# A change to a kernel

A Trainium2 kernel in raw Bass. Each change is traced through the code before it is run; then its result is given, and at the end why.

## The inputs

From the reference program:

~~~python
D_MODEL = 1024
BATCH = 1
SEQ = 1024
DEPTH = 2
DEC_BATCH = 8
DEC_SEQ = 16
PAST_LEN = 256
CHUNK = 64
QBLOCK = 128
RMS_EPS = 1e-6
NEG_BIG = -1e30
RWKV_HEADS = 8
RWKV_HEAD_DIM = 64
RWKV_WIDTH = RWKV_HEADS * RWKV_HEAD_DIM
DECAY_LORA = 64
AAA_LORA = 64
RWKV_SHIFT_WIDTH = 3 * RWKV_WIDTH + DECAY_LORA + AAA_LORA
GN_EPS = 64e-5
MLA_HEADS = 8
MLA_NOPE = 64
MLA_ROPE = 32
MLA_V = 64
MLA_Q_LORA = 384
MLA_KV_LORA = 256
MLA_WIDTH = MLA_HEADS * MLA_V
ROPE_THETA = 10000.0
SB_HEADS = 8
SB_HEAD_DIM = 64
SB_WIDTH = SB_HEADS * SB_HEAD_DIM
N_BRANCH = 3
IN_SIZES = (RWKV_SHIFT_WIDTH, RWKV_WIDTH, MLA_Q_LORA, MLA_KV_LORA, MLA_ROPE, MLA_WIDTH,
            SB_WIDTH, SB_WIDTH, SB_WIDTH, SB_WIDTH, N_BRANCH * D_MODEL)
D_IN = (RWKV_SHIFT_WIDTH + RWKV_WIDTH + MLA_Q_LORA + MLA_KV_LORA + MLA_ROPE + MLA_WIDTH
        + 4 * SB_WIDTH + N_BRANCH * D_MODEL)
RWKV_SIZES = (RWKV_WIDTH, RWKV_WIDTH, RWKV_WIDTH, DECAY_LORA, AAA_LORA)
~~~

The reference program's inputs, by name, type and shape:

~~~text
x_prompt: float32 [1, 1024, 1024]
x_sample: float32 [8, 16, 1024]
state_rwkv_wkv: float32 [2, 8, 8, 64, 64]
state_rwkv_shift: float32 [2, 8, 1, 1664]
cache_mla_ckv: float32 [2, 8, 256, 256]
cache_mla_krope: float32 [2, 8, 256, 32]
cache_sb_k: float32 [2, 8, 256, 8, 64]
cache_sb_v: float32 [2, 8, 256, 8, 64]
c_prompt: float32 [1, 1024]
c_sample: float32 [8, 1024]
w_ada: float32 [2, 1024, 3072]
b_ada: float32 [2, 3072]
norm_g: float32 [2, 1024]
w_in: float32 [2, 1024, 8480]
rwkv_mu: float32 [2, 1664]
rwkv_w0: float32 [2, 512]
rwkv_w_up: float32 [2, 64, 512]
rwkv_a0: float32 [2, 512]
rwkv_a_up: float32 [2, 64, 512]
rwkv_k_k: float32 [2, 512]
rwkv_k_a: float32 [2, 512]
rwkv_r_k: float32 [2, 512]
rwkv_gn_g: float32 [2, 512]
rwkv_gn_b: float32 [2, 512]
w_br_rwkv: float32 [2, 512, 1024]
mla_q_norm: float32 [2, 384]
mla_w_uq: float32 [2, 384, 768]
mla_kv_norm: float32 [2, 256]
mla_w_ukv: float32 [2, 256, 1024]
mla_qn_nope: float32 [2, 64]
mla_qn_rope: float32 [2, 32]
mla_kn_nope: float32 [2, 64]
mla_kn_rope: float32 [2, 32]
w_br_mla: float32 [2, 512, 1024]
w_br_sb: float32 [2, 512, 1024]
w_out: float32 [2, 1024, 1024]
~~~

## The kernel

This version passes the check below. Parts that the changes do not touch are left out, as marked.

~~~python
from contextlib import ExitStack, contextmanager
from dataclasses import dataclass
import numpy as np
import concourse.bass as bass
from concourse import mybir
ALU = mybir.AluOpType
ACT = mybir.ActivationFunctionType
AX = mybir.AxisListType
F32 = mybir.dt.float32
P = 128
D = 1024
KD = D // P
L = 2
TP = 1024
NB = 8
TS = 16
# ... lines 17 to 20 left out
TG = 384
NTG = T // TG
# ... lines 23 to 25 left out
QL, KVL, RP = 384, 256, 32
QK = 96
SK = PAST + TS
LAYERS = L
# ... lines 30 to 47 left out
def shape_constants():
# ... lines 49 to 66 left out
    first = np.where(t < TP, t % 64 == 0, (t - TP) % TS == 0)
# ... lines 68 to 80 left out
class InOrder:
    def __init__(self, eng, own):
        self.eng, self.own, self.n = eng, own, {}
    def __call__(self, ins, sem=None):
        sem = self.own if sem is None else sem
        self.n[sem.num] = self.n.get(sem.num, 0) + 1
        ins.then_inc(sem, 1)
# ... lines 88 to 94 stand in the diff
        self.k += 1
        sems = []
        for n in names:
            if self.first is None:
                sems.append(nc.alloc_semaphore(f"{n}_{self.k}"))
                self.first = sems[0].num
            else:
                sems.append(nc.alloc_semaphore(f"{n}_{self.k}", num=self.first + self.room * ((self.k + 1) % 2) + len(sems)))
        lo, hi = sems[0].num, sems[-1].num
        assert hi - lo == len(sems) - 1 < self.room
        with ExitStack() as ctx:
            def sb(name, shape, dt=F32):
                return ctx.enter_context(nc.sbuf_tensor(f"{name}_{self.k}", shape, dt))
# ... lines 108 to 116 left out
def build(nc, A, O, only=None):
    with ExitStack() as ctx:
        def sbt(name, shape, dt=F32):
            return ctx.enter_context(nc.sbuf_tensor(name, shape, dt))
        S = Stages(nc)
        y_tail = nc.alloc_semaphore("y_tail_stored")
        ps = ctx.enter_context(nc.psum_tensor("banks", [P, 8, 512], F32))
        hT = sbt("hT", [P, KD, T])
        cst = sbt("constants", [P, CONST_RESIDENT])
        ahead = sbt("weights_ahead", [P, 2 * (QL + KVL + RP)])
# ... lines 127 to 129 left out
                return A["consts"][:, a:a + w]
            return cst[:, a:a + w]
# ... lines 132 to 137 stand in the diff
            c, th = sb("c", [NC, D]), sb("c_tanh", [NC, D])
            @block.sync
# ... lines 140 to 152 left out
                    last = nc.tensor.transpose(ps[:, 0, k * NC:(k + 1) * NC], c[:, P * k:P * k + P], con("ident")[0:NC, 0:NC])
                last.then_inc(cT_ready, 1)
            @block.vector
            def _(dve):
# ... lines 157 to 162 left out
                nc.vector.tensor_copy(cT[:, :, 0:NC], ps[:, 0, 0:KD * NC].rearrange("p (k c) -> p k c", c=NC))
        for l in range(LAYERS):
            x_in = x_rows(A["x_prompt"], A["x_sample"]) if l == 0 else x_rows(O["y_prompt"], O["y_sample"])
            with ExitStack() as early:
                def keep(name, shape):
# ... lines 168 to 175 stand in the diff
                merge(nc, S, A, l, ps, con, hT, yg, gates, x_in, x_out, wg0, wgs0)
        nc.gpsimd.sem_clear(range(y_tail.num, y_tail.num + 1))
NC = 1 + NB
@dataclass
class EarlyTiles:
# ... lines 181 to 183 left out
    wl: object
    sh: object
# ... lines 186 to 192 stand in the diff
    names = ("b_loaded", "bg_loaded", "gates_stored", "w0_loaded", "w1_loaded", "w2_loaded", "w3_loaded", "x0_loaded", "x1_loaded", "x2_loaded", "lora_loaded", "shift_loaded", "first_loaded",
             "mod_used", "mod_added", "modT_ready", "modT_copied", "roots_done", "rstd_done", "xn_done", "x_turned", "turned_copied",
             "dve_scaled", "act_scaled", "new_scaled", "gate_ready", "gate_added", "rows_ready", "rows_copied", "projected", "evacuated", "shifted", "vec", "act_own")
    with S.stage(*names) as (block, sb, (b_loaded, bg_loaded, gates_stored, w0_loaded, w1_loaded, w2_loaded, w3_loaded, x0_loaded, x1_loaded, x2_loaded, lora_loaded, shift_loaded, first_loaded,
                                         mod_used, mod_added, modT_ready, modT_copied, roots_done, rstd_done, xn_done, x_turned, turned_copied,
                                         dve_scaled, act_scaled, new_scaled, gate_ready, gate_added, rows_ready, rows_copied, projected, evacuated, shifted, vec, act_own)):
        w_loaded, x_loaded = (w0_loaded, w1_loaded, w2_loaded, w3_loaded), (x0_loaded, x1_loaded, x2_loaded)
        X = sb("x_rows", [P, NT, D])
        w = [sb(f"w_ada{i}", [P, 2 * D]) for i in range(4)]
        w_lora, pad, d, mu = sb("w_lora_in", [P, KD, P]), sb("lora_padded", [P, PADW]), sb("lora_difference", [P, T]), sb("lora_mu", [P, 1])
        mod, bada = sb("mod", [P, 512]), sb("b_ada", [P, 512])
# ... lines 204 to 207 left out
        junk = sb("squares", [P, D])
        ss = sb("sum_squares", [P, NT])
        xn = [sb(f"xn{i}", [P, D]) for i in range(2)]
        @block.sync
        def _(sp):
            def load_w(k):
                if k >= 4:
                    sp.wait_ge(mod_used, k - 3)
                sp.dma_start(w[k % 4][:, :], A["w_ada"][l, k, :, 0:2 * D]).then_inc(w_loaded[k % 4], 16)
# ... lines 217 to 233 stand in the diff
            sp.wait_ge(rows_copied, 4)
            sp.dma_start(gates, gate[:, :, :]).then_inc(gates_stored, 16)
# ... lines 236 to 238 left out
        def _(pe):
            def lora(n):
# ... lines 241 to 246 left out
                for x in range(KD):
# ... lines 248 to 250 left out
                    last = mm(ps[:, 2 + n, 0:TG], w_lora[:, k, :], hT[:, k, c], start=(x == 0), stop=(x == KD - 1))
                last.then_inc(projected, 1)
            for k in range(KD):
                for i in MOD_TILES.get(k, ()):
                    pe.wait_ge(xn_done, i + 1)
                    if i >= 2:
                        pe.wait_ge(turned_copied, i - 1)
# ... lines 258 to 278 stand in the diff
            for j in range(4):
                sel = con("selp") if j < 2 else con("sels")
# ... lines 281 to 286 left out
        def _(act):
            own = InOrder(act, act_own)
            for q in range(3):
# ... lines 290 to 292 left out
                ACTE.activation(ss[:, 3 * q:3 * q + 3], ss[:, 3 * q:3 * q + 3], ACT.Sqrt, scale=1.0 / D, bias=con("eps")[:, 0:1]).then_inc(roots_done, 1)
# ... lines 294 to 300 left out
            for k in range(KD // 2, KD):
                ACTE.activation(hT[:, k, 0:TP], hT[:, k, 0:TP], ACT.Identity, scale=scaleT[:, k, 0:1], bias=shiftT[:, k, 0:1]).then_inc(act_scaled, 1)
# ... lines 303 to 324 left out
        def _(dve):
            own = InOrder(dve, vec)
            def tile(i):
                dve.wait_ge(x_turned, i + 1)
                for half in range(2):
                    last = V.tensor_copy(hT[:, 4 * half:4 * half + 4, P * i:P * i + P], ps[:, 4 + 2 * (i % 2) + half, :].rearrange("p (k n) -> p k n", k=4))
                own(last, turned_copied)
            own(V.memset(pad[:, 0:1], 0.0))
            for q in range(3):
                dve.wait_ge(roots_done, q + 1)
# ... lines 335 to 343 stand in the diff
                V.tensor_copy(shiftT[:, 4 * q:4 * q + 4, :], turned[:, q])
            for q in range(2):
                ins = V.scalar_tensor_tensor(scaleT[:, 4 * q:4 * q + 4, :], turned[:, 2 + q], 1.0, g[:, 4 * q:4 * q + 4].unsqueeze(2).broadcast_to([P, 4, NC]), ALU.add, ALU.mult)
            own(ins, modT_copied)
            for k in range(KD // 2):
                V.tensor_scalar(hT[:, k, 0:TP], hT[:, k, 0:TP], scaleT[:, k, 0:1], shiftT[:, k, 0:1], ALU.mult, ALU.add).then_inc(dve_scaled, 1)
            new = hT[:, :, TP:T].rearrange("p k (b t) -> p k b t", t=TS)
# ... lines 351 to 366 left out
            own(V.scalar_tensor_tensor(by_seq(E.lora), by_seq(d), mu[:, 0:1], new_pad[:, :, 1:], ALU.mult, ALU.add), shifted)
            V.tensor_copy(E.ends[:, 0:1], pad[:, TP:TP + 1])
            own(V.tensor_copy(E.ends[:, 1:], seqs(pad[:, 1 + TP:PADW])[:, :, TS]))
def pad_parts(g):
    a = TG * g
    if a + TG <= TP:
        return [(slice(0, TG), None, slice(1 + a, 1 + a + TG))]
# ... lines 374 to 380 stand in the diff
        R = RwkvTiles(
            RW=[keep(f"a_r_and_w{i}", [P, NT, 6, 64]) for i in range(2)], WS=keep("w_sample", [P, P]), BK=keep("k_and_b", [P, NT, 4, 64]), vT=keep("v_transposed", [P, T]),
            bonus=[keep(f"bonus{i}", [P, T]) for i in range(2)], zs=[keep(f"silu_z{i}", [P, T]) for i in range(2)],
# ... lines 384 to 394 stand in the diff
class RwkvTiles:
    y_tail: object
# ... lines 397 to 416 left out
def load_first(sp, A, l, con, R, h, nx, sem, tails=0, store_tail=None):
    n = 0
    if nx is not None:
# ... lines 420 to 424 left out
        if tails:
            sp.wait_ge(R.y_tail, tails)
# ... lines 427 to 429 left out
        for j in range(3):
            sp.dma_start(R.sh[:, j, :], A["shift0"][l, 4 * j + nx], allow_slow_non_contiguous=True).then_inc(sem, 16)
            n += 16
    else:
        for i in range(2):
            sp.dma_start(R.w[i][:, :, :], A["w_cols"][l, G_ZB + i]).then_inc(sem, 16)
# ... lines 436 to 438 left out
    if h is not None:
        sp.dma_start(R.S0[:, :], A["state0"][l, h]).then_inc(sem, 16)
# ... lines 441 to 453 left out
def rwkv_solve(nc, S, A, l, ps, con, yg, T_, h, nx, tails):
    ident = con("ident")
    V, mm = nc.vector, nc.tensor.matmul
# ... lines 457 to 460 left out
    with S.stage(*names) as (block, sb, (rows_ready, rows_copied, scores_ready, sc_masked, masked, akv_ready, akv_copied, power_ready, power_copied,
# ... lines 462 to 473 left out
        tail, before = h >= 1, h - 1
# ... lines 475 to 478 left out
        def _(sp):
            def store_tail():
                sp.wait_ge(tail_gated, 1)
                sp.dma_start(yg[0, before, :, tail_cols], T_.kT[:, tail_cols]).then_inc(T_.y_tail, 16)
            sp.wait_ge(first_loaded, load_first(sp, A, l, con, T_, h, nx, first_loaded, tails, store_tail if tail else None))
            if nx is None:
                sp.wait_ge(T_.y_tail, tails)
# ... lines 486 to 505 left out
        def _(pe):
# ... lines 507 to 561 left out
            def turn(i, k):
# ... lines 563 to 599 left out
                else:
# ... lines 601 to 603 left out
                    nc.tensor.transpose(ps[:, 2, 0:P], WP[i % 2][:, :], ident).then_inc(w_ready, 1)
# ... lines 605 to 775 left out
FILL = [(kind, g) for g in range(NTG) for kind in ("lw", "la")] + [(kind, g) for kind in ("k", "r", "ss", "v", "bs", "z") for g in range(NTG)]
# ... lines 777 to 781 left out
Y_GROUPS = ((NPT, NT), (0, 3), (3, 6), (6, NPT))
def fill_chunk(n):
# ... lines 784 to 786 left out
        chunk += 1
        end -= FILL_MID + FILL_ENDS[chunk] if chunk < NCK else end
# ... lines 789 to 814 stand in the diff
            fill_bank = [x % 6 for x in range(len(FILL))]
        turn_of = [fill_bank[:x].count(b) for x, b in enumerate(fill_bank)]
        lead, mid, ends = (FILL_LEAD, FILL_MID, FILL_ENDS) if prep else (GATE_LEAD, GATE_MID, (GATE_END,) * NCK)
        behind = 5 if prep else 2
        w = R.w
        t = [sb(f"temp{j}", [P, T]) for j in range(3)]
        kT, rT, aT = R.kT, sb("r_shifted", [P, T]), sb("a_gate", [P, T])
        if prep:
            wl, sh = R.wl, R.sh
# ... lines 824 to 831 left out
        if scan:
            RW, TM, SI, SS, Z = R.RW[h % 2], R.TM, R.SI, R.SS, R.Z
            Y = Z
            ST = sb("state", [P, P])
            S0 = R.S0
            SN = R.S0
            SD = sb("state_decayed", [P, P])
            U = sb("u_rows_sample", [P, P])
            wide = [sb(f"by_sequence{i}", [P, NB, 64]) for i in range(4)]
            y0 = sb("y_from_state", [P, P])
# ... lines 842 to 847 stand in the diff
            return slice(TG * g, TG * g + TG)
        turn_bank = (7, 7) if prep else (0, 1)
        def fill_dst(n):
            return ps[:, fill_bank[n], 0:TG]
        def released(eng, kind, g):
            n = FILL_AT[kind, g]
            eng.wait_ge(free[fill_bank[n]], turn_of[n] + 1)
        @block.sync
        def _(sp):
# ... lines 857 to 862 stand in the diff
            def store_ends(x, kind):
                j = mu_of[kind]
                sp.wait_ge(shifted, x + 1)
                sp.dma_start(O["shift_p"][l, 4 * j + nx], last_rows[:, j, 0:1]).then_inc(shift_stored, 16)
                sp.dma_start(O["shift_s"][l, 4 * j + nx], last_rows[:, j, 1:]).then_inc(shift_stored, 16)
            def store_y(q, sem):
                sp.wait_ge(y_gated, q + 1)
                sp.dma_start(yg[0, h, :, span(q)], out[:, span(q)]).then_inc(sem, 16)
            if prep:
                sp.wait_ge(fill_ready, FILL_AT["k", 2] + 1)
                sp.dma_start(w[0][:, :, :], A["w_cols"][l, G_V + nx]).then_inc(w0_loaded, 16)
                sp.wait_ge(fill_ready, FILL_AT["r", 2] + 1)
                sp.dma_start(w[1][:, :, :], A["w_cols"][l, G_ZA + nx]).then_inc(w1_loaded, 16)
# ... lines 876 to 885 stand in the diff
                if not prep:
                    for i in range(2):
                        sp.wait_ge(g_made, NTG * (i + 1))
                        sp.dma_start(zg[i], t[i][:, :]).then_inc(g_stored, 16)
                sp.wait_ge(y_stored, 32)
                sp.wait_ge(s_scaled, NCK + 2)
                for hh in range(2):
                    hc = slice(64 * hh, 64 * hh + 64)
                    sp.dma_start(O["wkv_p"][l, h, hc], ST[hc, hc]).then_inc(state_out, 16)
                if prep:
                    sp.wait_ge(shift_stored, 96)
                else:
# ... lines 898 to 905 stand in the diff
            else:
                sp.wait_ge(ends_stored, 32)
                sp.wait_ge(shift_stored, 96)
        @block.gpsimd
        def _(pool):
            G = nc.gpsimd
            if not scan:
                G.memset(R.SS[:, :, :], 0.0)
            if scan:
                pool.wait_ge(z_sigmoid, 1)
                G.tensor_tensor(R.zs[h % 2][:, :], R.zs[h % 2][:, :], t[2][:, :], ALU.mult).then_inc(z_gated, 1)
            for n in range(NCK):
                if scan and n + 1 < NCK:
                    pool.wait_ge(s_scaled, n + 3)
                    G.tensor_tensor(SD[:, :], ST[:, :], R.pend[h % 2][:, n + 1:n + 2].broadcast_to([P, P]), ALU.mult).then_inc(sd_made, 1)
# ... lines 921 to 926 left out
        def _(pe):
            mm = nc.tensor.matmul
            place = [0, 0]
            def fill(count):
                while count > 0 and place[0] < len(fills):
                    n, k = place
                    kind, g = fills[n]
                    c, dst = cols(g % NTG), fill_dst(n)
                    if k == 0:
# ... lines 936 to 943 stand in the diff
                            pe.wait_ge(w1_loaded, 16)
                        if kind == "ss" and g == 0:
# ... lines 946 to 948 left out
                    if kind == "lw":
                        last = mm(dst, wl[0:64, :], R.lora[0:64, c], start=True, stop=True)
                    elif kind == "la":
# ... lines 952 to 960 left out
                    if place[1] == (FILL_SIZE[n] if prep else KD):
# ... lines 962 to 965 left out
                return
            def turns(q, bank, at=0):
# ... lines 968 to 973 stand in the diff
            for hh, hc in enumerate(HALVES):
                last = mm(ps[:, 6 + hh, :], rows_of(RW[hc], i, 3), S0[hc, :], start=True, stop=True)
# ... lines 976 to 978 left out
            if prep:
# ... lines 980 to 983 left out
            for hh in range(2):
# ... lines 985 to 990 stand in the diff
                mm(ps[hc, 4, :], TM[:, i, 0, hc], wide[hh][:, :, :].rearrange("p b n -> p (b n)"), start=True, stop=False, skip_group_check=True)
            for hh, hc in enumerate(HALVES):
                mm(ps[hc, 4, :], TM[:, i, 1, hc], wide[2 + hh][:, :, :].rearrange("p b n -> p (b n)"), start=False, stop=False, skip_group_check=True)
# ... lines 994 to 999 stand in the diff
                if prep and n == 3:
# ... lines 1001 to 1009 left out
                for hh in range(2):
                    hc = slice(64 * hh, 64 * hh + 64)
# ... lines 1012 to 1029 stand in the diff
                pe.wait_ge(y_normed, 4)
                turns(3, 4)
        @block.scalar
        def _(act):
            own = InOrder(act, act_own)
            def evacuate(n):
                kind, g = fills[n]
                c, src = cols(g % NTG), fill_dst(n)
# ... lines 1038 to 1040 left out
                if kind == "g":
                    ACTE.activation(t[g // NTG][:, c], src, ACT.Sigmoid).then_inc(g_sigmoid, 1)
                    return
                if kind == "lw":
                    ACTE.activation(t[0][:, c], src, ACT.Sigmoid, bias=par[:, W0C:W0C + 1]).then_inc(free[fill_bank[n]], 1)
                elif kind == "la":
                    ACTE.activation(aT[:, c], src, ACT.Sigmoid, bias=par[:, A0:A0 + 1]).then_inc(free[fill_bank[n]], 1)
                elif kind == "z":
                    ACTE.activation(R.zs[nx % 2][:, c], src, ACT.Copy).then_inc(free[fill_bank[n]], 1)
                elif kind == "bs":
                    if g == 0:
                        act.wait_ge(r_done, 1)
                    ACTE.activation(rT[:, c], src, ACT.Copy).then_inc(free[fill_bank[n]], 1)
                else:
# ... lines 1055 to 1065 left out
                    ACTE.activation(raw_of[kind][:, c], src, ACT.Copy).then_inc(free[fill_bank[n]], 1)
            ACTE.preload_act_table_set("sigmoid_and_others")
            if scan:
                ACTE.activation(t[2][:, :], R.zs[h % 2][:, :], ACT.Sigmoid).then_inc(z_sigmoid, 1)
            for n in range(-1, NCK + 1):
# ... lines 1071 to 1075 left out
                if prep:
# ... lines 1077 to 1089 left out
                    if n == 2:
                        act.wait_ge(shifted, 1)
                        if scan:
                            act.wait_ge(z_gated, 1)
# ... lines 1094 to 1104 left out
                for q in range(4 if scan else 0):
# ... lines 1106 to 1108 left out
                    act.wait_ge(stat_in, q + 1)
                    own(ACTE.activation(sg, sg, ACT.Ln, scale=1.0 / 64, bias=con("eps")[:, 1:2]))
                    ACTE.activation(sg, sg, ACT.Exp, scale=-0.5).then_inc(stat_out, 1)
# ... lines 1112 to 1114 left out
        def _(dve):
# ... lines 1116 to 1125 left out
            def group(q):
                first, end = Y_GROUPS[q]
# ... lines 1128 to 1147 left out
            def norm(q):
                Yg, sg, m = group(q)
                dve.wait_ge(stat_out, q + 1)
                own(V.tensor_tensor(Yg, Yg, sg.unsqueeze(2).broadcast_to([P, m, 64]), ALU.mult), y_normed)
            def gate(q, bank, at=0):
                c = span(q)
                dve.wait_ge(y_turned, q + 1)
# ... lines 1155 to 1182 left out
            def latent_gates(n):
                for q in range(len(fills)):
                    if not prep and chunk_of(q) == n:
                        dve.wait_ge(g_sigmoid, q + 1)
                        c = cols(q % NTG)
                        V.tensor_tensor(t[q // NTG][:, c], t[q // NTG][:, c], fill_dst(q), ALU.mult).then_inc(g_made, 1)
            for n in range(NCK + 1):
                if n == 0:
                    latent_gates(-1)
                if scan and n < NCK:
# ... lines 1193 to 1199 left out
                    if n == 13 and not prep:
                        squares(2)
                    dve.wait_ge(s_ready, n + 2)
                    if n >= 1:
                        dve.wait_ge(sd_made, n)
                    for hh in range(2):
                        hc = slice(64 * hh, 64 * hh + 64)
# ... lines 1207 to 1212 stand in the diff
                        released(dve, "lw", 2)
                        own(V.tensor_tensor_scan(t[1][:, :], kT[:, :], t[0][:, :], 0.0, ALU.mult, ALU.add))
# ... lines 1215 to 1220 left out
                    for g in range(NTG):
                        if fill_chunk(FILL_AT["ss", g]) == n:
                            dve.wait_ge(fill_ready, FILL_AT["ss", g] + 1)
                            own(V.tensor_scalar(t[0][:, cols(g)], fill_dst(FILL_AT["ss", g]), 1e-24, None, ALU.max), maxed if g == NTG - 1 else None)
                            V.engine_nop().then_inc(free[fill_bank[FILL_AT["ss", g]]], 1)
# ... lines 1226 to 1263 left out
                if scan and n == (11 if prep else 10):
                    dve.wait_ge(z_gated, 1)
# ... lines 1266 to 1270 left out
def latent_attention(nc, S, A, O, l, ps, con, hT, yg, zg, ahead):
    ident = con("ident")
    V, mm = nc.vector, nc.tensor.matmul
    NL = QL + KVL + RP
    with ExitStack() as ctx:
# ... lines 1276 to 1282 left out
        with S.stage(*names) as (block, sb, (wa_loaded, wb_loaded, wc_loaded, ahead_loaded, loaded, cached_loaded, wz0_loaded, wz1_loaded, wr_loaded, z_ready, z_sigmoid, z_made,
# ... lines 1284 to 1308 left out
            def _(sp):
# ... lines 1310 to 1320 left out
                for i in range(NT):
                    sp.wait_ge(normed, i + 1)
                    sp.dma_start(O["ckv"][l, P * i:P * i + P, :], lat[i % 2][:, QL:QL + KVL]).then_inc((stored0, stored1)[i % 2], 16)
                sp.dma_start(ahead[:, 0:4 * P].rearrange("p (k n) -> p k n", k=2), A["w_ukv"][l, 0]).then_inc(ahead_loaded, 16)
                sp.dma_start(ahead[:, 4 * P:7 * P].rearrange("p (k n) -> p k n", k=3), A["w_uq"][l, 0, :, :, 0:P]).then_inc(ahead_loaded, 16)
                sp.wait_ge(kr_done, 1)
                sp.dma_start(O["kropeT"][l], kr[:, :]).then_inc(kr_stored, 16)
# ... lines 1328 to 1330 left out
                sp.wait_ge(ahead_loaded, 32)
                sp.wait_ge(cached_loaded, 16)
            @block.tensor
            def _(pe):
# ... lines 1335 to 1343 left out
                def turn(i):
# ... lines 1345 to 1351 left out
                    nc.tensor.transpose(ps[0:RP, 5, 2 * P:3 * P], lat[i % 2][:, QL + KVL:NL], ident).then_inc(turned, 1)
# ... lines 1353 to 1482 left out
def latent_pairs(nc, S, A, O, l, ps, con, latT, cqT, qr, zs, yg, zg, ahead):
    ident = con("ident")
    V, mm, Copy = nc.vector, nc.tensor.matmul, ACT.Copy
# ... lines 1486 to 1535 left out
    with S.stage(*names) as (block, sb, (once_loaded, par_loaded, ahead_loaded, w0_loaded, w1_loaded, qa_loaded, qb_loaded, gate0_loaded, gate1_loaded,
# ... lines 1537 to 1540 left out
        w_loaded, gate_loaded, y_stored = (w0_loaded, w1_loaded), (gate0_loaded, gate1_loaded), (y0_stored, y1_stored, y2_stored)
# ... lines 1542 to 1545 left out
        E = [sb(f"exponentials{i}", [P, TP]) for i in range(3)]
# ... lines 1547 to 1574 left out
        def _(sp):
            def weights(h):
# ... lines 1577 to 1581 left out
                if h == 2:
                    sp.dma_start(ahead[:, 0:KD * P].rearrange("p (k n) -> p k n", k=KD), A["w_cols"][l, G_SQ]).then_inc(ahead_loaded, 16)
                sp.dma_start(wkv[h][:, :, :], A["w_ukv"][l, h]).then_inc(w_loaded[h % 2], 16)
                sp.dma_start(wq[h][:, :, :], A["w_uq"][l, h, :, :, 0:P]).then_inc(w_loaded[h % 2], 16)
# ... lines 1586 to 1594 left out
            def gate(h):
                sp.dma_start(ZS[h][:, :], zg[h]).then_inc(gate_loaded[h], 16)
            def store(h, part):
# ... lines 1598 to 1601 left out
                sp.dma_start(yg[1, h, :, c], OT[:, c]).then_inc(y_stored[part], 16)
            sp.dma_start(par[:, :], A["lat_par"][l]).then_inc(par_loaded, 16)
            for hh in range(2):
                sp.dma_start(K[hh][64:QK, T:ROWS], A["krT"][l]).then_inc(once_loaded, 16)
                sp.dma_start(K[hh][64:QK, 0:T], O["kropeT"][l]).then_inc(once_loaded, 16)
# ... lines 1607 to 1620 left out
            for part in range(3):
                sp.wait_ge(y_stored[part], 16 * HP)
            sp.wait_ge(ahead_loaded, 16)
# ... lines 1624 to 1650 left out
        def _(pe):
            def begin(n):
                kind, h, p, step = fills[n]
                if kind == "norm" and p == LA_PREP[0] and h >= 1:
                    pe.wait_ge(w_loaded[h % 2], 32 * ((h + 1) // 2))
# ... lines 1656 to 1776 left out
        def _(act):
# ... lines 1778 to 1802 left out
            def exps(u):
# ... lines 1804 to 1808 left out
                do(E[u % 3][:, 0:width(u)], sbank(u)[:, 0:width(u)], ACT.Exp, bias=mx[:, u:u + 1], scale=scale, accum_out=rsum[:, u:u + 1]).then_inc(exps_done, 1)
# ... lines 1810 to 1819 left out
            def rows(u):
# ... lines 1821 to 1825 left out
                if h >= 1 and kind == "s":
                    act.wait_ge(y_stored[2], 16 * h)
                elif h >= 1 and i in (5, 2):
                    act.wait_ge(y_stored[i // 3], 16 * h)
# ... lines 1830 to 1908 left out
def stick_breaking(nc, S, A, O, l, ps, con, hT, yg, ahead, wg0, wgs0):
    ident = con("ident")
    V, Copy, mm = nc.vector, ACT.Copy, nc.tensor.matmul
    NU, NK = len(SB_UNITS), PAST + P
    OUT, FB = 6, 7
# ... lines 1914 to 1922 left out
        own = range(9 + 12 * h, min(21 + 12 * h, len(bank)))
# ... lines 1924 to 1935 left out
    before = [sum(groups(x) for x in range(u)) for u in range(len(units) + 1)]
# ... lines 1937 to 1941 left out
    with S.stage(*names) as (block, sb, (w0_loaded, w1_loaded, w2_loaded, kc_loaded, vc_loaded, fill_ready, free4, free5, free7, zeroed, spread,
                                         gate_made, z_ready, taken, weighed, turned, turned_copied, o_ready, o_copied, gated,
                                         kv_stored0, kv_stored1, y_stored0, y_stored1, wg_loaded, wg_sums, vec)):
        w_loaded, free = (w0_loaded, w1_loaded, w2_loaded), {4: free4, 5: free5, FB: free7}
        kv_stored, y_stored = (kv_stored0, kv_stored1), (y_stored0, y_stored1)
# ... lines 1947 to 1970 left out
        def _(sp):
            def load(kind, h):
# ... lines 1973 to 1975 left out
                if n >= 4:
                    sp.wait_ge(fill_ready, NTG * (n - 2))
                sp.dma_start(w_of[n][:, :, :], A["w_cols"][l, column[kind] + h]).then_inc(w_loaded[n % 3], 16)
# ... lines 1979 to 1990 left out
            def store_keys(h):
# ... lines 1992 to 1994 left out
                sp.dma_start(O["sbkT"][l, h], K[h % 2][:, :]).then_inc(kv_stored[h % 2], 16)
            def store_values(h):
# ... lines 1997 to 1999 left out
                sp.dma_start(O["sbv"][l].rearrange("(i p) (h n) -> h p i n", p=P, n=P)[h], VR[h % 2][:, :, :]).then_inc(kv_stored[h % 2], 16)
            def store_rows(h, part):
# ... lines 2002 to 2005 left out
                sp.dma_start(yg[2, h, :, c], OT[h % 2][:, c]).then_inc(y_stored[h % 2], 16)
# ... lines 2007 to 2034 left out
            for i in range(2):
                sp.wait_ge(kv_stored[i], 32 * HP // 2)
                sp.wait_ge(y_stored[i], 48 * HP // 2)
        @block.gpsimd
        def _(pool):
# ... lines 2040 to 2054 left out
            for h in range(HP):
# ... lines 2056 to 2059 left out
                for j in range(NPT + 1):
                    c = tile_cols(h, j)
                    pool.wait_ge(o_copied, (NPT + 1) * h + j + 1)
                    pool.wait_ge(gate_made, NTG * (h + 1))
# ... lines 2064 to 2067 left out
        def _(pe):
            def fill(n):
                kind, h = pieces[n // NTG]
                g, wn = n % NTG, n // NTG
                if wn >= 1:
                    pe.wait_ge(w_loaded[wn % 3], 16 * ((wn + 2) // 3))
# ... lines 2074 to 2160 left out
        def _(act):
            copy = nc.scalar.activation
            def evacuate(n):
# ... lines 2164 to 2182 left out
                else:
                    if h >= 1:
                        act.wait_ge(gate_made, NTG * (h - 1) + g + 1)
# ... lines 2186 to 2207 left out
            def rows(u):
# ... lines 2209 to 2213 left out
                if kind == "s" and h >= 2:
                    act.wait_ge(y_stored[h % 2], 48 * (h // 2))
# ... lines 2216 to 2247 left out
def quarter_sums(eng, own, w, s, half, sem=None):
# ... lines 2249 to 2253 left out
def merge(nc, S, A, l, ps, con, hT, yg, gates, x_in, x_out, wg0, wgs0):
    V, mm = nc.vector, nc.tensor.matmul
# ... lines 2256 to 2258 left out
    with S.stage(*names) as (block, sb, (y0_loaded, y1_loaded, wg0_loaded, wg1_loaded, wb0_loaded, wb1_loaded, gate_sums, branch_sums, y_sums, h_sums,
# ... lines 2260 to 2294 left out
        def _(sp):
            for u, (tp, b, m) in enumerate(units):
# ... lines 2297 to 2304 left out
                if u == 0:
                    sp.dma_start(Y[0][:, :, :], yg[0, :, :, 0:THALF].rearrange("h p t -> p h t")).then_inc(y_loaded[0], 16)
# ... lines 2307 to 2559 left out
def lay_out(i):
# ... lines 2561 to 2579 left out
    vec = [i["rwkv_mu"][:, W0 * j:W0 * j + W0] for j in range(3)]
# ... lines 2581 to 2604 left out
OUT_SHAPES = {
# ... lines 2606 to 2622 left out
def kernel(**inputs):
# ... lines 2624 to 2627 left out
    A = {n: nc.dram_tensor("in_" + n, v.shape, F32, kind="ExternalInput").ap() for n, v in arrays.items()}
    O = {n: nc.dram_tensor("out_" + n, s, F32, kind="ExternalOutput").ap() for n, s in OUT_SHAPES.items()}
# ... lines 2630 to 2632 left out
~~~

## The check

Each version is built for the chip and then run in the instruction-level simulator with its race detector on. The run must end, and the outputs must be finite and agree with the reference within bounds. A version can fail by a data race, a semaphore race, a deadlock, NaN or inf, wrong values, a read of memory that it has not written, or a refusal by the build. The simulator fills memory that was never written with NaN and refuses most reads of bytes that still belong to an earlier tile. The race detector takes semaphore waits and drains, with what follows from them, as order. Queue order serves between TensorE's matmuls and transposes, except in the row-tile case below; on another engine it does not order a compute instruction's write after an earlier compute instruction's read, whatever the distance. It also counts as data races, when nothing orders them, two engines on one PSUM bank and 32-partition quadrant, reads included; two matmuls from different row tiles of one tiling mode into one bank and quadrant; and two Pool instructions in which different Q7 cores both read or both write the same 16 partitions, the cores being counted from each operand's start partition. A wait on an engine's compute instruction covers its earlier compute instructions. Most reads of SBUF or PSUM bytes last written under another tensor's name are refused, padding included.

## Change 1, to the kernel above

~~~diff
--- before.py
+++ after.py
@@ -88,7 +88,7 @@
         self.eng.wait_ge(sem, self.n[sem.num])
 class Stages:
     def __init__(self, nc):
-        self.nc, self.k, self.first, self.room = nc, 0, None, 48
+        self.nc, self.k, self.first, self.room = nc, 0, None, 52
     @contextmanager
     def stage(self, *names):
         nc = self.nc
@@ -132,6 +132,7 @@
         yg = nc.dram_tensor("y_gated", (3, HP, P, T), F32).ap()
         gates = nc.dram_tensor("gate_rows", (P, 2, D), F32).ap()
         zg = nc.dram_tensor("latent_gates", (2, P, T), F32).ap()
+        mods = nc.dram_tensor("modulation_rows", (P, 512), F32).ap()
         x_out = x_rows(O["y_prompt"], O["y_sample"])
         cT = sbt("conditioningT", [P, KD, 32])
         with S.stage("consts_loaded", "c_loaded", "tanh_done", "silu_done", "cT_ready", "vec") as (block, sb, (consts_loaded, c_loaded, tanh_done, silu_done, cT_ready, vec)):
@@ -168,8 +169,8 @@
                     return early.enter_context(nc.sbuf_tensor(f"{name}_{S.k}", shape, F32))
                 E = EarlyTiles(par=[keep(f"parameters{i}", [P, 14]) for i in range(2)], kT=keep("k_shifted", [P, T]), w=[keep(f"w_piece{i}", [P, KD, P]) for i in range(2)],
                                wl=keep("w_lora", [P, P]), sh=keep("shift_in", [P, 3, NB]), ends=keep("lora_ends", [P, 1 + NB]), lora=ahead[:, 0:T])
-                modulation(nc, S, A, l, ps, con, gates, x_in, hT, cT, E)
-                rwkv(nc, S, A, O, l, ps, con, hT, yg, zg, ahead, E, y_tail)
+                modulation(nc, S, A, l, ps, con, gates, x_in, hT, cT, E, mods)
+                rwkv(nc, S, A, O, l, ps, con, hT, yg, zg, ahead, E, y_tail, cT, mods)
             latent_attention(nc, S, A, O, l, ps, con, hT, yg, zg, ahead)
             with nc.sbuf_tensor(f"w_gate_ahead_{S.k}", [P, 2, KD, P], F32) as wg0, nc.sbuf_tensor(f"w_gate_sums_ahead_{S.k}", [P, 3, KD // 2, P], F32) as wgs0:
                 stick_breaking(nc, S, A, O, l, ps, con, hT, yg, ahead, wg0, wgs0)
@@ -186,7 +187,7 @@
     ends: object
     lora: object
 MOD_TILES = {0: (0, 1, 2), 1: (3,), 2: (4, 5), 4: (6,), 5: (7, 8)}
-def modulation(nc, S, A, l, ps, con, gates, x_state, hT, cT, E):
+def modulation(nc, S, A, l, ps, con, gates, x_state, hT, cT, E, mods):
     ident = con("ident")
     V, ACTE, mm = nc.vector, nc.scalar, nc.tensor.matmul
     x_prompt, x_sample = x_state
@@ -217,17 +218,22 @@
             for q in range(3):
                 sp.dma_start(X[:, 3 * q:min(3 * q + 3, NPT), :], x_prompt[:, 3 * q:min(3 * q + 3, NPT), :]).then_inc(x_loaded[q], 16)
             sp.dma_start(X[:, NPT, :], x_sample).then_inc(x_loaded[2], 16)
-            for k in range(4):
-                load_w(k)
-            sp.dma_start(bada[:, :], A["b_ada"][l]).then_inc(b_loaded, 16)
+            if l == 0:
+                for k in range(4):
+                    load_w(k)
+                sp.dma_start(bada[:, :], A["b_ada"][l]).then_inc(b_loaded, 16)
+            else:
+                sp.dma_start(mod[:, :], mods).then_inc(b_loaded, 16)
             sp.dma_start(g[:, :], A["norm_g"][l]).then_inc(b_loaded, 16)
-            for k in range(4, KD):
-                load_w(k)
+            if l == 0:
+                for k in range(4, KD):
+                    load_w(k)
             sp.dma_start(w_lora[:, :, :], A["w_cols"][l, G_LORA]).then_inc(lora_loaded, 16)
             sp.dma_start(mu[:, :], A["mu_lora"][l]).then_inc(shift_loaded, 16)
             sp.dma_start(seqs(pad[:, 1 + TP:PADW])[:, :, 0], A["shift0"][l, 12], allow_slow_non_contiguous=True).then_inc(shift_loaded, 16)
             for q in range(4):
-                sp.wait_ge(mod_used, 5 + q)
+                if l == 0:
+                    sp.wait_ge(mod_used, 5 + q)
                 sp.dma_start(w[q][:, :].rearrange("p (k n) -> p k n", k=2), A["w_ada"][l, 2 * q:2 * q + 2, :, 2 * D:3 * D].rearrange("k p n -> p k n")).then_inc(w_loaded[q], 16)
             sp.dma_start(bgate[:, :], A["b_gate"][l]).then_inc(bg_loaded, 16)
             count = load_first(sp, A, l, con, E, None, 0, first_loaded)
@@ -258,21 +264,28 @@
                     for x in range(KD):
                         last = nc.tensor.transpose(ps[:, 4 + 2 * (i % 2) + x // 4, P * (x % 4):P * (x % 4) + P], xn[i % 2][:, P * x:P * x + P], ident)
                     last.then_inc(x_turned, 1)
-                pe.wait_ge(w_loaded[k % 4], 16 * (k // 4 + 1))
-                for q in range(4):
-                    last = mm(ps[32 * q:32 * q + 32, 0, :], cT[:, k, :], w[k % 4][:, 512 * q:512 * q + 512], start=(k == 0), stop=(k == KD - 1))
-                last.then_inc(mod_used, 1)
-            pe.wait_ge(mod_added, 1)
-            for x in range(4):
-                last = nc.tensor.transpose(ps[:, 1, P * x:P * x + P], mod[:, P * x:P * x + P], ident)
-            last.then_inc(modT_ready, 1)
+                if l == 0:
+                    pe.wait_ge(w_loaded[k % 4], 16 * (k // 4 + 1))
+                    for q in range(4):
+                        last = mm(ps[32 * q:32 * q + 32, 0, :], cT[:, k, :], w[k % 4][:, 512 * q:512 * q + 512], start=(k == 0), stop=(k == KD - 1))
+                    last.then_inc(mod_used, 1)
+                elif k == 1:
+                    pe.wait_ge(b_loaded, 32)
+                    for x in range(4):
+                        last = nc.tensor.transpose(ps[:, 1, P * x:P * x + P], mod[:, P * x:P * x + P], ident)
+                    last.then_inc(modT_ready, 1)
+            if l == 0:
+                pe.wait_ge(mod_added, 1)
+                for x in range(4):
+                    last = nc.tensor.transpose(ps[:, 1, P * x:P * x + P], mod[:, P * x:P * x + P], ident)
+                last.then_inc(modT_ready, 1)
             lora(0)
             pe.wait_ge(modT_copied, 1)
             for j in range(2):
                 for kk in range(2):
                     for q in range(4):
                         if j == 0 and kk == 0:
-                            pe.wait_ge(w_loaded[q], 48)
+                            pe.wait_ge(w_loaded[q], 48 if l == 0 else 16)
                         last = mm(ps[32 * q:32 * q + 32, j, :], cT[:, 2 * q + kk, :], w[q][:, D * kk + 512 * j:D * kk + 512 * j + 512], start=(kk == 0), stop=(kk == 1))
                 last.then_inc(gate_ready, 1)
             lora(1)
@@ -335,9 +348,10 @@
                 V.reciprocal(ss[:, 3 * q:3 * q + 3], ss[:, 3 * q:3 * q + 3]).then_inc(rstd_done, 1)
                 for i in range(3 * q, 3 * q + 3):
                     tile(i)
-            dve.wait_ge(mod_used, KD)
             dve.wait_ge(b_loaded, 32)
-            own(V.tensor_tensor(mod[:, :], ps[:, 0, :], bada[:, :], ALU.add), mod_added)
+            if l == 0:
+                dve.wait_ge(mod_used, KD)
+                own(V.tensor_tensor(mod[:, :], ps[:, 0, :], bada[:, :], ALU.add), mod_added)
             dve.wait_ge(modT_ready, 1)
             turned = ps[:, 1, :].rearrange("p (x q n) -> p q x n", x=4, q=4)[:, :, :, 0:NC]
             for q in range(2):
@@ -374,7 +388,7 @@
     return [(slice(0, TP - a), None, slice(1 + a, 1 + TP)), (slice(TP - a, TG), "s", slice(1 + TP, PADW))]
 def seqs(ap):
     return ap.rearrange("p (b t) -> p b t", t=TS + 1)
-def rwkv(nc, S, A, O, l, ps, con, hT, yg, zg, ahead, E, y_tail):
+def rwkv(nc, S, A, O, l, ps, con, hT, yg, zg, ahead, E, y_tail, cT, mods):
     with ExitStack() as ctx:
         def keep(name, shape):
             return ctx.enter_context(nc.sbuf_tensor(f"{name}_{S.k}", shape, F32))
@@ -384,11 +398,11 @@
             pend=[keep(f"decay_of_chunk{i}", [P, TP // 64 + NB]) for i in range(2)], par=E.par,
             TM=keep("bk_and_vu_rows", [P, NT, 4, P]), SI=keep("scores_r", [P, NPT, 2, P]), SS=keep("scores_r_sample", [P, 2, 2 * P]),
             Z=keep("z_solved", [P, NT, P]), st=keep("statistics", [P, 2 * NT]), kT=E.kT, w=E.w, wl=E.wl, sh=E.sh, S0=keep("sample_states", [P, NB * 64]), lora=E.lora, ends=E.ends, y_tail=y_tail)
-        rwkv_fused(nc, S, A, O, l, ps, con, hT, yg, zg, ahead, R, None, 0)
+        rwkv_fused(nc, S, A, O, l, ps, con, hT, yg, zg, ahead, R, None, 0, cT, mods)
         for h in range(HP):
             nx = h + 1 if h + 1 < HP else None
             rwkv_solve(nc, S, A, l, ps, con, yg, R, h, nx, y_tails(l, h))
-            rwkv_fused(nc, S, A, O, l, ps, con, hT, yg, zg, ahead, R, h, nx)
+            rwkv_fused(nc, S, A, O, l, ps, con, hT, yg, zg, ahead, R, h, nx, cT, mods)
 def y_tails(l, heads):
     return 32 * ((HP - 1) * l + heads)
 @dataclass
@@ -789,26 +803,28 @@
     return chunk
 GATE_FILL = [("g", n) for n in range(2 * NTG)]
 GATE_LEAD, GATE_MID, GATE_END = 18, 1, 2
+MOD_CHUNKS = (4, 7, 10, 11, 13, 14)
 def gate_chunk(n):
     end = KD * (n + 1) - GATE_LEAD
     return -1 if end <= 0 else min(NCK, -(-end // (GATE_MID + GATE_END)) - 1)
-def rwkv_fused(nc, S, A, O, l, ps, con, hT, yg, zg, ahead, R, h, nx):
+def rwkv_fused(nc, S, A, O, l, ps, con, hT, yg, zg, ahead, R, h, nx, cT, mods):
     ident = con("ident")
     V, ACTE = nc.vector, nc.scalar
     MU, W0C, A0, KK, KA, RK, GG, GB, OMU, OKA = 0, 3, 4, 5, 6, 7, 8, 9, 10, 13
     scan, prep = h is not None, nx is not None
+    next_mod = not prep and l + 1 < LAYERS
     names = ("w0_loaded", "w1_loaded", "par_done", "fill_ready", "free0", "free1", "summed", "exps_done",
              "z_sigmoid", "shifted", "squared", "maxed", "rooted", "prod_done", "r_done", "shift_stored", "free2", "free3", "free4", "free5", "free7",
              "state_out", "u_ready", "u_added", "y_ready", "y_copied", "s_ready", "s_scaled",
-             "stat_in", "stat_out", "y_normed", "y_turned", "y_gated", "y_stored", "z_gated", "sd_made", "g_sigmoid", "g_made", "g_stored", "ahead_loaded", "ends_stored", "vec", "act_own")
+             "stat_in", "stat_out", "y_normed", "y_turned", "y_gated", "y_stored", "z_gated", "sd_made", "g_sigmoid", "g_made", "g_stored", "ahead_loaded", "ends_stored", "wm0_loaded", "wm1_loaded", "bm_loaded", "mod_used", "mod_added", "mod_stored", "vec", "act_own")
     with S.stage(*names) as (block, sb, (w0_loaded, w1_loaded, par_done, fill_ready, free0, free1, summed, exps_done,
                                          z_sigmoid, shifted, squared, maxed, rooted, prod_done, r_done, shift_stored, free2, free3, free4, free5, free7,
                                          state_out, u_ready, u_added, y_ready, y_copied, s_ready, s_scaled,
-                                         stat_in, stat_out, y_normed, y_turned, y_gated, y_stored, z_gated, sd_made, g_sigmoid, g_made, g_stored, ahead_loaded, ends_stored, vec, act_own)):
+                                         stat_in, stat_out, y_normed, y_turned, y_gated, y_stored, z_gated, sd_made, g_sigmoid, g_made, g_stored, ahead_loaded, ends_stored, wm0_loaded, wm1_loaded, bm_loaded, mod_used, mod_added, mod_stored, vec, act_own)):
         free = {0: free0, 1: free1, 2: free2, 3: free3, 4: free4, 5: free5, 7: free7}
         fills, chunk_of = (FILL, fill_chunk) if prep else (GATE_FILL, gate_chunk)
         if not prep:
-            fill_bank = [(0, 1, 7)[x % 3] for x in range(len(GATE_FILL))]
+            fill_bank = [x % 2 for x in range(len(GATE_FILL))]
         elif scan:
             fill_bank = [0, 1, 2, 3, 0, 1, 3] + [(0, 1, 7)[x % 3] if 7 + x < FILL_AT["v", 1] else x % 2 for x in range(len(FILL) - 7)]
         else:
@@ -842,6 +858,10 @@
             st = R.st
             sq = wide[0]
             out = kT
+        if next_mod:
+            wm = [sb(f"w_ada{i}", [P, 2 * D]) for i in range(2)]
+            wm_loaded = (wm0_loaded, wm1_loaded)
+            mod = sb("modulation", [P, 512])
         def span(q):
             return slice(P * Y_GROUPS[q][0], P * Y_GROUPS[q][1])
         def cols(g):
@@ -857,6 +877,13 @@
             if not scan:
                 sp.dma_start(O["shift_p"][l, 12], R.ends[:, 0:1]).then_inc(ends_stored, 16)
                 sp.dma_start(O["shift_s"][l, 12], R.ends[:, 1:]).then_inc(ends_stored, 16)
+            def load_mod(k):
+                if k >= 2:
+                    sp.wait_ge(mod_used, k - 1)
+                sp.dma_start(wm[k % 2][:, :], A["w_ada"][l + 1, k, :, 0:2 * D]).then_inc(wm_loaded[k % 2], 16)
+            if next_mod:
+                for k in range(2):
+                    load_mod(k)
             if scan:
                 sp.wait_ge(s_scaled, 2)
                 sp.dma_start(O["wkv_s"][l, h], SN[:, :]).then_inc(state_out, 16)
@@ -876,10 +903,20 @@
                 for x, kind in enumerate("kr"):
                     store_ends(x, kind)
             else:
+                if next_mod:
+                    for k in range(2, 4):
+                        load_mod(k)
+                    sp.dma_start(mod[:, :], A["b_ada"][l + 1]).then_inc(bm_loaded, 16)
+                    for k in range(4, 6):
+                        load_mod(k)
                 sp.dma_start(ahead[:, :].rearrange("p (k n) -> p k n", k=2), A["w_lat"][l, :, 0:2]).then_inc(ahead_loaded, 16)
             if scan:
+                if next_mod:
+                    load_mod(6)
                 for q in range(2):
                     store_y(q, y_stored)
+                if next_mod:
+                    load_mod(7)
             if prep:
                 store_ends(2, "v")
             if scan:
@@ -898,8 +935,13 @@
                     sp.wait_ge(g_stored, 32)
                     sp.wait_ge(ahead_loaded, 16)
                 store_y(2, R.y_tail if prep else y_stored)
+                if next_mod:
+                    sp.wait_ge(mod_added, 1)
+                    sp.dma_start(mods, mod[:, :]).then_inc(mod_stored, 16)
                 if not prep:
                     store_y(3, y_stored)
+                if next_mod:
+                    sp.wait_ge(mod_stored, 16)
                 sp.wait_ge(state_out, 48)
                 if not prep:
                     sp.wait_ge(y_stored, 64)
@@ -936,8 +978,8 @@
                         if prep:
                             if turn_of[n] >= 1:
                                 pe.wait_ge(free[fill_bank[n]], turn_of[n])
-                        elif n >= 3:
-                            pe.wait_ge(g_made, n - 2)
+                        elif n >= 2:
+                            pe.wait_ge(g_made, n - 1)
                         if kind == "v" and g == 0:
                             pe.wait_ge(w0_loaded, 16)
                         if kind == "z" and g == 0:
@@ -968,6 +1010,13 @@
                 for x, i in enumerate(range(*Y_GROUPS[q])):
                     last = nc.tensor.transpose(ps[:, bank, at + P * x:at + P * x + P], Y[:, i, :], ident)
                 last.then_inc(y_turned, 1)
+            def mod_rows(k):
+                if not next_mod:
+                    return
+                pe.wait_ge(wm_loaded[k % 2], 16 * (k // 2 + 1))
+                for q in range(4):
+                    last = mm(ps[32 * q:32 * q + 32, 7, :], cT[:, k, :], wm[k % 2][:, 512 * q:512 * q + 512], start=(k == 0), stop=(k == KD - 1))
+                last.then_inc(mod_used, 1)
             i = NPT
             for hh, hc in enumerate(HALVES):
                 mm(ps[:, 4 + hh, :], R.WS[hc, :], S0[hc, :], start=True, stop=True)
@@ -985,6 +1034,7 @@
                 hc = slice(64 * hh, 64 * hh + 64)
                 last = mm(ps[:, 2, hc], SS[:, hh, 0:P], U[:, hc], start=False, stop=True, skip_group_check=True)
             last.then_inc(y_ready, 1)
+            mod_rows(0)
             fill(behind)
             pe.wait_ge(u_added, 2)
             for hh, hc in enumerate(HALVES):
@@ -994,6 +1044,7 @@
             for hh, hc in enumerate(HALVES):
                 last = mm(ps[hc, 4, :], ident[hc, hc], S0[hc, :], start=False, stop=True, skip_group_check=True)
             last.then_inc(s_ready, 1)
+            mod_rows(1)
             fill(behind)
             for n in range(NCK):
                 i, c = divmod(n, 2)
@@ -1012,18 +1063,22 @@
                     last = mm(ps[:, ub, hc], SI[:, i, hh, :], TM[:, i, 2 + c, hc], start=False, stop=True, skip_group_check=True)
                 last.then_inc(y_ready, 1)
                 fill(ends[n])
+                if n in MOD_CHUNKS:
+                    mod_rows(2 + MOD_CHUNKS.index(n))
                 if n == (10 if prep else 9):
                     pe.wait_ge(y_normed, 2)
                     if prep:
                         pe.wait_ge(free[7], fill_bank.count(7))
                     else:
-                        pe.wait_ge(g_made, NTG + 1)
+                        pe.wait_ge(g_made, NTG + 2)
                     turns(0, turn_bank[0], 384)
                     turns(1, turn_bank[0])
                 if n == 15:
                     pe.wait_ge(y_normed, 3)
                     if prep:
                         pe.wait_ge(y_gated, 2)
+                    else:
+                        pe.wait_ge(g_made, 2 * NTG)
                     turns(2, turn_bank[1])
             fill(1000)
             if not prep:
@@ -1207,6 +1262,10 @@
                         ins = V.scalar_tensor_tensor(ST[hc, hc], ps[hc, 6, hc], R.pend[h % 2][hc, n:n + 1], SD[hc, hc], ALU.mult, ALU.add)
                     own(ins, s_scaled)
                 latent_gates(n)
+                if next_mod and n == 15:
+                    dve.wait_ge(mod_used, KD)
+                    dve.wait_ge(bm_loaded, 16)
+                    own(V.tensor_tensor(mod[:, :], ps[:, 7, :], mod[:, :], ALU.add), mod_added)
                 if prep:
                     if n == 0:
                         released(dve, "lw", 1)
~~~

### Trace

1. Hunks, in order.
- Room goes 48 to 52. A DRAM tensor `mods` (P,512) is added and passed with `cT`.
- Modulation SP: at l=1 it loads `mod` from `mods`, skips eight `w_ada` loads, and drops the `mod_used` waits.
- Modulation PE: at l=1 there are no mod matmuls. The four transposes into bank 1 move to k==1, and the gate wait becomes 16.
- Modulation DVE: at l=1 the bias add goes.
- Fused names: six semaphores are added. Gate fill banks go from (0,1,7) to x%2. Tiles `wm[2]` [P,2048] and `mod` [P,512] are added.
- Fused SP: eight `load_mod` calls, the bias load, and the `mods` store.
- Fused PE: `g_made` waits change, and `mod_rows(0..7)` writes bank 7.
- Fused DVE: at n==15 it adds bank 7 to `mod`.

2. Semaphore count. The fused names number 8+13+7+13=41, plus 6 new and `vec`, `act_own`, giving 49. The assert `hi - lo < self.room` reads 48 < 52 and holds. Two alternating windows take 104 numbers, under the 256 of the chip.

3. Modulation at l=1. `b_loaded` counts `mod` (16) and `g` (16), so `pe.wait_ge(b_loaded, 32)` needs both in full. All 128x512 elements of `mod` are written by that DMA under its own name. Transposes go to bank 1. `tile(i)` uses banks 4 to 7 and lora uses 2 to 4, so nothing else printed is on bank 1 then. DVE reads it after `modT_ready`, and the gate matmul into bank 1 follows `pe.wait_ge(modT_copied, 1)`. `w_loaded[q]` receives one DMA, and 16 matches. At l=0 each gets two, then a third: 48. The printed waits on `mod_used` and `mod_added` all carry `l == 0`. Lines 294-300 and 303-324 are left out.

4. Does `mods` hold data when read? It is stored after `sp.wait_ge(mod_added, 1)`, and `sp.wait_ge(mod_stored, 16)` ends that in the same stage. `next_mod` is true only for l=0 and nx None, which is the last fused call. All 128 partitions are written, since q=0..3 each write 32 rows. These are the same shapes as the former bank 0 product, with the same `cT` and column slices, and `w_ada[l + 1]`. The values agree.

5. `wm` slot reuse. `load_mod(k)` waits `mod_used >= k-1`. For k=2 that is 1, after `mod_rows(0)`. For k=5 it is 4, after `mod_rows(3)`. For k=7 it is 6, after `mod_rows(5)`. PE waits `16*(k//2+1)`: k=0 gives 16, k=3 gives 32, k=7 gives 64. At most one DMA per slot semaphore is in flight, because the next load of a slot follows the matmul that waited for the last. No partial counts mix.

6. Is there a cycle through SP? The order is load 0, 1; `s_scaled` 2; load 2, 3, bias, 4, 5; `ahead`; load 6; `store_y(0)`, `store_y(1)`; load 7. `mod_rows(2)` is at chunk 4, 3 at 7, 4 at 10, 5 at 11, 6 at 13, 7 at 14.
- Load 6 needs `mod_used` 5, from chunk 10, and is used at 13.
- Load 7 needs `y_gated` 2 and `mod_used` 6 (chunk 11). The turns for q=0,1 are issued at PE n==9, and the DVE block `n == (11 if prep else 10)` follows. The rest of the body of that block is left out, but it sits before chunk 14.
- DVE at 15 waits `mod_used` 8 from PE chunk 14. SP then waits `y_gated` 3 before `mod_added`, and both come from DVE without needing anything later in SP's queue. No cycle shows.
- The early wait for `s_scaled` 2 delays load 2 only, and `mod_rows(0)` and `(1)` use loads already issued.

7. Gate fills on two banks. `gate_chunk` gives: n=0 and 1, -1; n=2, end 6, chunk 1; n=3, end 14, chunk 4; n=4, end 22, chunk 7; n=5, end 30, chunk 9. Fill 3 starts at unit 24 (chunk 2) and needs `g_made` 2, met at DVE n==0. Fill 4 starts at unit 32 (chunk 4) and needs 3, met at DVE 1. Fill 5 starts at unit 40 (chunk 7) and needs 4, met at DVE 4. Each wait covers the previous user of the bank.

8. Fill 2 starts at unit 16 and now needs `g_made` 1, which DVE gives only in `latent_gates(-1)` at loop n==0. Can the lead fill block before DVE gets there? If all 18 units ran before `s_ready` 1, and DVE needs that one first, PE and DVE would stop for ever. The line that spends the lead is left out. The schedule function puts 18 units before chunk 0, and two `fill(behind)` calls of 2 units are printed there. If the lead includes them, 14 units come first, 16 are reached after the first `behind`, and unit 16 falls in the call after `s_ready` 1, where the wait is harmless. The count in `gate_chunk` fits that reading exactly, though it does not prove it.

9. Bank 7 before `mod_rows(0)`. The sample product `mm(ps[:, 6 + hh, :], ...)` wrote bank 7, and its reader is in left-out lines. `mod_rows(0)` waits only `wm_loaded[0]`. It stands after the matmul that consumes `U`, which must wait for the evacuation that made U. If that evacuation read all four banks first, the order holds; if `y0` is taken from bank 7 later, the two engines meet there. The printed lines do not decide it. The old third fill on bank 7 is covered either way only from the point where unit 16 ran.

10. Bank 7 later. The old fill 5 held bank 7 to chunk 9 with no conflict, and the printed loop uses banks 6, `ub` and the turn banks 0 and 1. At the last call `turn_bank` is (0, 1). Turns 0 and 1 go into bank 0 after `g_made` 5, which covers fills 0, 2 and 4. Turn 2 goes into bank 1 after `g_made` 6. The closing `turns(3, 4)` uses bank 4. The DVE read of bank 7 waits `mod_used` 8, and no matmul writes there after it. The four q groups lie in separate quadrants of bank 7, so each `start` clears only its own bits, as the Trainium skill's PSUM page describes the zero region.

11. Operands. The DVE add takes one PSUM and one SBUF input, which is legal, and writes `mod` in place after `bm_loaded` 16. New SBUF is 18 KiB per partition, in a stage that omits the preparation tiles; the total cannot be formed. `cT` is persistent and read whole, as before.

12. Weighing. Nothing printed fails. Two places rest on left-out lines: the early wait of fill 2 (a hang if the lead is spent at once) and `mod_rows(0)` on bank 7 (a race if `y0` is read late). The placement after the U matmul and the lead arithmetic both favour order. The riskiest new access is the bank 7 write in `mod_rows(0)`, closed if the `u_added` wait before the U matmul covers the bank 7 read. The forecast is a pass, with a bank conflict as the main alternative.

Verdict before the run: it passes the check (chance of passing: 64 in 100).

### Result

The version passed the check. It also gave the right result on a Trainium2 chip.

## Why change 1 passed

A near version deadlocked:

~~~text
DeadlockException: Deadlock detected!
simulate(): machine quiescent with 65 timeline(s) still parked — deadlock:
  core 0 I-8271: parked on SemWait { wait: SyncWait { sync_type: semaphore, id: 128, ant_name: Some("s_scaled_11"), wait_mode: sem_ge_imm, wait_value: Some(2), wait_reg: None }, receive_overhead_ns: 0 }
  core 0 I-8316: parked on SemWait { wait: SyncWait { sync_type: semaphore, id: 128, ant_name: Some("s_scaled_11"), wait_mode: sem_ge_imm, wait_value: Some(3), wait_reg: None }, receive_overhead_ns: 35 }
[cut]
~~~

From that version to this one:

~~~diff
--- before.py
+++ after.py
@@ -878,4 +878,11 @@
                 sp.dma_start(O["shift_p"][l, 12], R.ends[:, 0:1]).then_inc(ends_stored, 16)
                 sp.dma_start(O["shift_s"][l, 12], R.ends[:, 1:]).then_inc(ends_stored, 16)
+            def load_mod(k):
+                if k >= 2:
+                    sp.wait_ge(mod_used, k - 1)
+                sp.dma_start(wm[k % 2][:, :], A["w_ada"][l + 1, k, :, 0:2 * D]).then_inc(wm_loaded[k % 2], 16)
+            if next_mod:
+                for k in range(2):
+                    load_mod(k)
             if scan:
                 sp.wait_ge(s_scaled, 2)
@@ -897,10 +904,6 @@
                     store_ends(x, kind)
             else:
-                def load_mod(k):
-                    if k >= 2:
-                        sp.wait_ge(mod_used, k - 1)
-                    sp.dma_start(wm[k % 2][:, :], A["w_ada"][l + 1, k, :, 0:2 * D]).then_inc(wm_loaded[k % 2], 16)
                 if next_mod:
-                    for k in range(4):
+                    for k in range(2, 4):
                         load_mod(k)
                     sp.dma_start(mod[:, :], A["b_ada"][l + 1]).then_inc(bm_loaded, 16)
~~~

The change could most easily break in the circle between SP, PE and DVE. PE reaches `mod_rows(0)` before the matmul that ends in `last.then_inc(s_ready, 1)`, and there it stops at `pe.wait_ge(wm_loaded[k % 2], 16 * (k // 2 + 1))`. SP itself stops at `sp.wait_ge(s_scaled, 2)`.

This version issues `load_mod(0)` and `load_mod(1)` above that SP wait. Neither load waits on anything, since `if k >= 2` skips `mod_used`. So `mod_rows(0)` can run, the first `s_ready` follows, and DVE can raise `s_scaled`. `mod_rows(1)` stands after that `s_ready`, and its load is issued too.

The near version issued every `load_mod`, the first two included, below the wait. PE needed `wm[0]`, its load sat behind `s_scaled` 2, and `s_scaled` needed the `s_ready` that PE had not yet given. The message shows two instructions parked on `s_scaled_11`, for 2 and for 3. They are likely SP's `sp.wait_ge(s_scaled, 2)` and Pool's `pool.wait_ge(s_scaled, n + 3)` at n=0; the PE wait is not in the printed part.

The deciding rule comes from the code and the message: a load queued behind a wait cannot feed the instruction on which that wait depends. The near version on a chip: not run.

The trace in hindsight. Step 6 decided it: "`mod_rows(0)` and `(1)` use loads already issued". It contains one false phrase, "delays load 2 only": the wait also holds back loads 3 to 7, the bias and `ahead`, all later in SP's queue. They are harmless there, because load 2 is first used at chunk 4. The trace did not say what would follow if the first two loads stood below that wait.

The recounts hold: 49 semaphores, gate chunks 1, 4, 7 and 9, `g_made` 5 and 6, and 18 KiB. Steps 8 and 9 rested on left-out lines, the lead split and the reader of bank 7. The passing run shows neither the hang nor the bank conflict.

To carry over. When a DMA load is added to feed an early matmul, check every wait ahead of it in the issuing queue, and whether that wait depends on an instruction behind the matmul.
